# A change to a kernel

A Trainium2 kernel in raw Bass. Each change is traced through the code before it is run; then its result is given, and at the end why.

## The inputs

From the reference program:

~~~python
D_MODEL = 1024
BATCH = 1
SEQ = 512
DEPTH = 2
HEAD_DIM = 64
ROPE_THETA = 10000.0
EPS = 1e-6
NEG_INF = -1e30
Q_BLOCK = 128
MLA_HEADS = 8
MLA_Q_RANK = 256
MLA_KV_RANK = 128
MLA_NOPE_DIM = 64
MLA_ROPE_DIM = 32
MLA_V_DIM = 64
DIL_PATTERNS = ((128, 1), (512, 4), (2048, 16))
DIL_HEADS_PER_GROUP = 4
DIL_HEADS = DIL_HEADS_PER_GROUP * len(DIL_PATTERNS)
BAND_BLOCK = 128
NA_HEADS = 8
NA_KH = 8
NA_KW = 16
GRID_W = 64
N_BRANCH = 3
D_FF = -(-(8 * D_MODEL) // (3 * 256)) * 256
A_COLS = MLA_Q_RANK + MLA_KV_RANK + MLA_ROPE_DIM
B_COLS = 3 * DIL_HEADS * HEAD_DIM
C_COLS = 3 * NA_HEADS * HEAD_DIM
G_COLS = N_BRANCH * D_MODEL
IN_COLS = A_COLS + B_COLS + C_COLS + G_COLS
IN_SPLITS = (MLA_Q_RANK, MLA_Q_RANK + MLA_KV_RANK, A_COLS, A_COLS + B_COLS, A_COLS + B_COLS + C_COLS)
A_OUT = MLA_HEADS * MLA_V_DIM
B_OUT = DIL_HEADS_PER_GROUP * HEAD_DIM
C_OUT = NA_HEADS * HEAD_DIM
N_MIXERS = 2
N_RET = (DEPTH + 1) // 2
N_LRU = DEPTH // 2
RET_HEADS = D_MODEL // 256
def setup_inputs(seed=0):
    out = dict(first_inputs(seed))
    for name, value in second_inputs(seed + 1).items():
        if name != "x":
            out[name + "_2"] = value
    return out
def setup_inputs(seed=0):
    import zlib
    import numpy as np
    out = dict(_drawn_inputs(seed))
    spreads = {}
    factors = {'g_mix': 7.623, 'g_q': 8.0, 'g_kv': 8.0, 'lru_gate_b_2': 23.541, 'g_ffn': 3.283}
    for name, (base, spread) in spreads.items():
        noise = np.random.default_rng([zlib.crc32(name.encode()), seed]).standard_normal(out[name].shape)
        drawn = base * np.exp(spread * noise) if base else spread * noise
        out[name] = __import__('jax').numpy.asarray(drawn.astype(out[name].dtype))
    for name, factor in factors.items():
        out[name] = (out[name] * factor).astype(out[name].dtype)
    return out
~~~

## The kernel

This version passes the check below. Parts that the changes do not touch are left out, as marked.

~~~python
import concourse.bass as bass
from concourse import mybir
import numpy as np
from contextlib import ExitStack
F32 = mybir.dt.float32
F32R = mybir.dt.float32r
BF16 = mybir.dt.bfloat16
ALU = mybir.AluOpType
ACT = mybir.ActivationFunctionType
AX = mybir.AxisListType
NT = 8
S = 512
# ... lines 13 to 17 left out
EPS = 1e-6
MLA_SCALE = 96.0 ** -0.5
A0, B0, C0, G0 = 0, 416, 2720, 4256
BPERM = list(range(0, 16)) + list(range(32, 48)) + list(range(16, 32)) + list(range(48, 64))
SWAP = list(range(16, 32)) + list(range(0, 16))
# ... lines 23 to 67 left out
    def wait_ge(self, sem, *event):
        key = (sem,) + event
        at = self.book.level.get(key, 0)
        least = max(self.carried, self.book.halved.get(key, -1))
        self.weights(at, least)
        self.carried = least
        self.level = max(self.level, at)
        if self.sems is not None:
            n = self.book.number[key]
            if self.passed.get(sem, 0) < n:
                self.e.wait_ge(self.sems[sem], n)
                self.passed[sem] = n
    def tell(self, sem, *event, by=1):
        self.count[sem] = n = self.count.get(sem, 0) + by
        for one in (event if isinstance(event[0], tuple) else (event,)):
            key = (sem,) + one
            assert self.sems is None or self.book.number[key] >= n, key
            self.book.number[key] = max(n, self.book.number.get(key, 0))
            self.book.level[key] = self.level
            self.book.halved[key] = max(self.carried, self.next - 1)
        self.last = (sem, n)
        return (self.sems[sem] if self.sems is not None else None), by
# ... lines 90 to 100 left out
def part(ap, i, n=512):
    return ap[:, n * i:n * (i + 1)]
# ... lines 103 to 121 left out
class Mem:
    def __init__(self, nc, ctx, A):
        self.nc, self.A = nc, A
        self.bank = [ctx.enter_context(nc.psum_tensor(f"bank{i}", [128, 512], F32))[:, :] for i in range(8)]
# ... lines 126 to 137 left out
        self.ident = self.place("ident", o, 128)
        self.cols = self.place("cols", o + 128, NCOL)
# ... lines 140 to 147 left out
        self.ones, self.neg1, self.gel, self.negh, self.vtmp = cut(1), cut(1), cut(1), cut(12), cut(12)
        self.rcol, self.r1col, self.r2col, self.hcol = cut(4), cut(4), cut(4), cut(4)
        self.mn, self.den, self.rd, self.lnb = cut(8), cut(8), cut(8), cut(4)
        self.mv, self.qcol, self.bst, self.sp4 = cut(8), cut(8), cut(24), cut(12)
        self.sp2, self.hgr, self.hgi = self.col("a_param"), self.col("gb_r"), self.col("gb_i")
        o = (o + 15) // 16 * 16
        self.rrow = self.place("rrow", o, 512)
# ... lines 155 to 170 left out
    def T(self, name, off, n=1.0, dt=F32):
        return self.place(name, self.PB + int(off * 512), int(n * 512) * (2 if dt == BF16 else 1), dt)
    def block1(self):
        T, R = self.T, F32R
        self.acc = [T(f"acc{i}", i) for i in range(8)]
        self.ya = T("yah", 8, 4, R), T("yal", 12, 4, R)
        self.yb = T("ybh", 16, 2, R), T("ybl", 18, 2, R)
        self.yc = T("ych", 8, 4, R), T("ycl", 12, 4, R)
# ... lines 179 to 185 stand in the diff
        self.m_zkv = (T("m_zkvh", 50, 1, R), T("m_zkvl", 51, 1, R))
        self.m_p = [T(f"m_p{i}", o) for i, o in enumerate((52, 53, 54, 59))]
        self.m_t, self.m_kf = T("m_t", 55), T("m_kf", 56)
        self.sqkv, self.sqb = self.m_yt, T("sqb", 58)
# ... lines 190 to 215 left out
        T, R = self.T, F32R
# ... lines 217 to 238 left out
class Pe(Line):
    def __init__(self, *args):
        super().__init__(*args)
        self.tenant, self.chunk, self.pos, self.turn = {}, -1, 8, {}
        self.book.plan = []
    def mm(self, out, l, r, start, stop, inside=False):
        return self.e.matmul(out, l, r, start=start, stop=stop, skip_group_check=inside)
    def tr(self, out, in_):
        return self.e.transpose(out, in_, self.m.ident)
    def claim(self, b, sem, *event):
        if b in self.tenant:
            self.wait_ge(*self.tenant[b])
        self.tenant[b] = (sem,) + event
        return self.m.bank[b]
# ... lines 253 to 262 left out
        key = (c,) if c else (c, self.pos // 4)
# ... lines 264 to 273 left out
    def tile(self, n, k, K, x, desc, b, free):
        w = self.take([desc(n, k)])
        out = self.claim(b, *free) if k == 0 else self.m.bank[b]
        xh = x[0](k)
        self.wait_ge("wh", *w[3])
        self.mm(out, w[1], xh, k == 0, False)
        self.mm(out, w[1], x[1](k), False, False)
        self.wait_ge("wl", *w[3])
        t = self.mm(out, w[2], xh, False, k == K - 1)
        said = self.spent(w) + ([("acc",) + n] if k == K - 1 else [])
        if said:
            t.then_inc(*self.tell("mm", *said))
    def group(self, tiles, K, x, desc, banks, frees, extra={}, ks=None):
        for k in ks or range(K):
            for n, b, free in zip(tiles, banks, frees):
                self.tile(n, k, K, x, desc, b, free)
            if k in extra:
                extra[k]()
    def steps(self, n, K, x, desc, b, free):
# ... lines 293 to 309 stand in the diff
            if k in extra:
                extra[k]()
    def halves(self, tiles, K, x, desc, banks, frees, extra={}, one_bank=True):
        kept = []
        if self.pos % 8 + len(tiles) * K > 8 * RING:
            self.skip()
        for h in range(2):
            c = slice(256 * h, 256 * h + 256)
            for k in range(K):
                for i, n in enumerate(tiles):
# ... lines 320 to 326 left out
                    xh = x[0](k, h)
# ... lines 328 to 340 left out
    def z(self, *N):
        m = self.m
        def hi(k):
            self.wait_ge("zh", *N, k)
            return m.zh[k]
        def lo(k):
            self.wait_ge("zl", *N, k)
            return m.zl[k]
        return hi, lo
# ... lines 350 to 354 left out
        def lo(k, h):
            self.wait_ge("zl", *N, k, h)
            return m.zl[k][:, 256 * h:256 * h + 256]
        return hi, lo
    def z_whole(self):
        return lambda k: self.m.zh[k], lambda k: self.m.zl[k]
    def z_tokens(self):
        return lambda k, t: part(self.m.zh[k], t, 128), lambda k, t: part(self.m.zl[k], t, 128)
# ... lines 363 to 368 left out
    def sums(self, ps, at, src, start):
        for r in range(4):
            first = start and r == 0
            i = self.mm(ps[:, at + r:at + r + 1], part(src, r, 128), self.m.ones, first, first or r == 3, not first)
        return i
    def rows(self, b, col):
# ... lines 375 to 383 stand in the diff
        return go
    def spread(self, N):
        def go():
            self.claim(7, "rr", *N)
            self.wait_ge("pw", *N)
            self.wait_ge("idn", "ident")
            self.rows(7, self.m.rcol).then_inc(*self.tell("st", "rows", *N))
        return go
# ... lines 392 to 405 left out
    def ahead(self):
        self.weights(self.level + 2 - self.lead)
# ... lines 408 to 410 left out
    def cp(self, out, in_, scale=1.0):
        return self.e.activation(out, in_, ACT.Copy, scale=scale)
# ... lines 413 to 418 left out
        for key, sem, cut in pieces(c):
            self.wait_ge(sem, *key)
            self.cp(m.wh[c % RING][:, cut], m.raw[c % RAWS][:, cut]).then_inc(*self.tell("wh", *key))
class Dve(Splitter):
    def tt(self, out, a, b, op):
        return self.e.tensor_tensor(out, a, b, op)
    def ts(self, out, a, s1, s2, op0, op1):
        return self.e.tensor_scalar(out, a, s1, s2, op0, op1)
    def stt(self, out, a, s, b, op0, op1):
        return self.e.scalar_tensor_tensor(out, a, s, b, op0, op1)
    def lo(self, out, src, hi):
        return self.e.tensor_tensor(out, src, b32(hi), ALU.subtract)
# ... lines 431 to 436 left out
        for key, sem, cut in pieces(c):
# ... lines 438 to 440 left out
class Pool(Line):
    def tt(self, out, a, b, op):
        return self.e.tensor_tensor(out, a, b, op)
    def ts(self, out, a, s1, s2, op0, op1):
        return self.e.tensor_scalar(out, a, s1, s2, op0, op1)
# ... lines 446 to 455 left out
        for key, sem, cut in pieces(c):
# ... lines 457 to 465 left out
def scalar_x(L, N, i, g, also=None):
# ... lines 467 to 475 left out
        L.fn(m.sp if i else m.sqb, x, ACT.Square, scale=also[:, i:i + 1]).then_inc(*L.tell("cp", "sqb", *N, i))
def vector_x(L, N, i, g, also=False):
# ... lines 478 to 490 left out
def vector_stat(L, N):
    m = L.m
    L.wait_ge("st", "stat", *N)
    L.ts(m.vtmp[:, 0:4], m.bank[6][:, 0:4], 1.0 / 1024, EPS, ALU.mult, ALU.add).then_inc(*L.tell("rv", *N))
def gpsimd_stat(L, N):
    m = L.m
    L.wait_ge("rv", *N)
    L.rsqrt(m.rcol, m.vtmp[:, 0:4], 4).then_inc(*L.tell("pw", *N))
def scalar_rows(L, N):
    L.wait_ge("st", "rows", *N)
    L.cp(L.m.rrow, L.m.bank[7]).then_inc(*L.tell("rr", *N))
def sync_start(L):
    m, A = L.m, L.m.A
    L.e.dma_start(m.raw[0][:, 0:512], A["wts"][0][:, 0:512]).then_inc(*L.tell("rawf", 0, 0, by=16))
    L.e.dma_start(m.x[0], A["xT"][:, 0:512]).then_inc(*L.tell("xi0", "x", by=16))
    L.e.dma_start(m.cols, A["cols"]).then_inc(*L.tell("cst", "cols", by=16))
    L.e.dma_start(m.raw[0][:, 512:1024], A["wts"][0][:, 512:1024]).then_inc(*L.tell("raw0", 0, 1, by=16))
    for i in range(1, 8):
        L.e.dma_start(m.x[i], part(A["xT"], i)).then_inc(*L.tell(f"xi{i}", "x", by=16))
        if i == 1:
            L.e.dma_start(m.raw[1], A["wts"][1]).then_inc(*L.tell("raw1", 1, by=16))
        if i == 5:
            L.e.dma_start(m.ident, A["ident"]).then_inc(*L.tell("idn", "ident", by=16))
    L.loaded = 2
    L.weights(0)
def scalar_start(L):
    g = L.m.col("g_mix0")
    L.lead = 0
    L.weights(0)
    L.wait_ge("cst", "cols")
# ... lines 521 to 524 left out
def vector_start(L):
# ... lines 526 to 531 left out
    L.wait_ge("cst", "cols")
    for i in range(8):
        L.weights(i // 2)
        L.wait_ge(f"xi{i}", "x")
        vector_x(L, ("mix", 0), i, m.col("g_mix0"))
def gpsimd_start(L):
# ... lines 538 to 558 stand in the diff
    v12 = m.b_v12[p].rearrange("p (r c) -> p r c", r=4)
    L.wait_ge("pw", "mix", l)
    for r in rs:
        c = m.rcol[:, r:r + 1]
        L.wait_ge("mm", "acc", "bv", l, p, r)
        ps = m.bank[BV_BANK[p][r]]
        L.cp(v0[:, r, :, 0:64], ps[:, 0:128].rearrange("p (h d) -> p h d", h=2), c)
        L.cp(v12[:, r, :], ps[:, 128:384], c).then_inc(*L.tell("hi", "bv", l, p, r))
def vector_bv(L, l, p, rs=range(4)):
    m = L.m
    v0 = m.b_v0[p].rearrange("p (r h d) -> p r h d", r=4, h=2)
    for r in rs:
        L.wait_ge("hi", "bv", l, p, r)
        ps = m.bank[BV_BANK[p][r]]
        L.lo_scaled(v0[:, r, :, 64:128], ps[:, 0:128].rearrange("p (h d) -> p h d", h=2), m.rcol[:, r:r + 1],
                    v0[:, r, :, 0:64]).then_inc(*L.tell("lo", "bv", l, p, r))
def scalar_b(L, n):
    _, l, p, g, w = n
    L.wait_ge("mm", "acc", *n)
# ... lines 578 to 584 stand in the diff
    L.wait_ge("cp", *n)
    L.wait_ge("ev", *L.turned)
    L.e.stream_shuffle(m.m_sh, m.b_qk[p][2 * g + w], SWAP).then_inc(*L.tell("ev", "shift", *n))
    L.wait_ge("ev", "shift", *n)
    L.tt(m.m_sh, m.m_sh, m.b_rs, ALU.mult).then_inc(*L.tell("ev", "sin", *n))
def gpsimd_b(L, n):
    _, l, p, g, w = n
    x = L.m.b_qk[p][2 * g + w]
    L.wait_ge("ev", "shift", *n)
    L.wait_ge("ev", "b_tab", l)
    L.tt(x, x, L.m.b_rc, ALU.mult).then_inc(*L.tell("pl", *n))
def vector_b_add(L, n):
    _, l, p, g, w = n
    x = L.m.b_qk[p][2 * g + w]
    L.wait_ge("pl", *n)
# ... lines 600 to 632 stand in the diff
    for t in range(4):
        ps, cs = L.claim(V_BANK[t], "lo", "mv", l, t), slice(128 * t, 128 * t + 128)
        L.wait_ge("wh", *w[3])
        L.mm(ps, zh[:, cs], w[1], True, False)
        L.mm(ps, zl[:, cs], w[1], False, False)
# ... lines 638 to 643 stand in the diff
    scalar_rows(L, N)
# ... lines 645 to 719 stand in the diff
        L.wait_ge("hi", "mv", l, t)
        L.lo(vv[:, t, :, 64:128], m.bank[V_BANK[t]].rearrange("p (h d) -> p h d", h=8), vv[:, t, :, 0:64]).then_inc(
            *L.tell("lo", "mv", l, t))
    L.ahead()
# ... lines 724 to 747 stand in the diff
    L.wait_ge("lo", "zkv", l)
    ps = L.claim(k_bank(p), "lo", "k", l, 2 * p)
    L.wait_ge("wh", *w[3])
    L.mm(ps, w[1], zh, True, False)
    L.mm(ps, w[1], zl, False, False)
    L.wait_ge("wl", *w[3])
    L.mm(ps, w[2], zh, False, True).then_inc(*L.tell("mm", ("acc", "k", l, p), *L.spent(w)))
def scalar_k_even(L, l, p):
    m = L.m
    L.wait_ge("mm", "acc", "k", l, p)
    if p:
        L.wait_ge("lo", "k", l, 2 * p - 1)
        L.wait_ge("qk", "mla", l, 8 * p - 5)
    L.cp(m.m_kf[0:64], m.bank[k_bank(p)][64:128]).then_inc(*L.tell("cp", "kf", l, p))
    L.cp(m.m_k[0][0][0:64], m.bank[k_bank(p)][0:64]).then_inc(*L.tell("hi", "k", l, 2 * p))
def vector_k_even(L, l, p):
    m = L.m
    L.wait_ge("hi", "k", l, 2 * p)
    L.lo(m.m_k[0][1][0:64], m.bank[k_bank(p)][0:64], m.m_k[0][0][0:64]).then_inc(*L.tell("lo", "k", l, 2 * p))
def scalar_k_odd(L, l, p):
    m = L.m
    if p:
        L.wait_ge("qk", "mla", l, 8 * p - 1)
    L.wait_ge("cp", "kf", l, p)
    L.cp(m.m_k[1][0][0:64], m.m_kf[0:64]).then_inc(*L.tell("hi", "k", l, 2 * p + 1))
def vector_k_odd(L, l, p):
    m = L.m
    L.wait_ge("hi", "k", l, 2 * p + 1)
    L.lo(m.m_k[1][1][0:64], m.m_kf[0:64], m.m_k[1][0][0:64]).then_inc(*L.tell("lo", "k", l, 2 * p + 1))
def tensor_q(L, l, h):
    m = L.m
    rp = [h * 96 + 64 + d for d in range(32)]
    cols = [h * 96 + d for d in range(64)] + rp + rp[16:] + rp[:16]
    ps = L.claim(q_bank(h), "ev", "q", l, h)
    for k in range(2):
# ... lines 783 to 790 left out
        said = L.spent(w) + ([("acc", "q", l, h)] if k else [])
        if said:
            i.then_inc(*L.tell("mm", *said))
        yield
def vector_q_turn(L, l, h):
# ... lines 796 to 802 stand in the diff
    L.wait_ge("ev", "q", l, h)
    if h > 1:
        L.wait_ge("qk", "mla", l, 4 * h - 5)
    L.cp(m.m_q[h % 2][0], m.m_qf).then_inc(*L.tell("hi", "q", l, h))
def gpsimd_q(L, l, h):
    m = L.m
    L.wait_ge("hi", "q", l, h)
    L.tt(m.m_q[h % 2][1], m.m_qf, b32(m.m_q[h % 2][0]), ALU.subtract).then_inc(*L.tell("pl", "ql", l, h))
def scalar_exp(L, i, P, src, *key):
    m, c = L.m, i % 8
    L.fn(P, src, ACT.Exp, scale=-1.0, bias=m.mn[:, c:c + 1], accum_out=m.den[:, c:c + 1]).then_inc(*L.tell("ex", *key, i))
# ... lines 814 to 817 left out
def gpsimd_div(L, i, P, *key):
    m, c = L.m, i % 8
    L.wait_ge("rc", *key, i)
    L.ts(P, P, m.rd[:, c:c + 1], 1.0, ALU.mult, ALU.mult).then_inc(*L.tell("sc", *key, i))
# ... lines 822 to 830 left out
def vector_y_add(L, yt, yf, h, *key, view=None, oview=None):
# ... lines 832 to 837 left out
    L.tt(o, y, t, ALU.add).then_inc(*L.tell("ev", "y", *key, h))
def scalar_y(L, yf, hi, i, at, *key):
    L.wait_ge("ev", "y", *key, 2 * i + 1)
    L.cp(part(hi, at), yf).then_inc(*L.tell("hi", "y", *key, i))
def y_low(key, i):
    return ("pl" if key[0] == "mla" else "lo", "y") + key + (i,)
def vector_y(L, yf, hi, lo, i, at, *key):
    L.wait_ge("hi", "y", *key, i)
    L.lo(part(lo, at), yf, part(hi, at)).then_inc(*L.tell("lo", "y", *key, i))
def gpsimd_y(L, yf, hi, lo, i, at, *key):
# ... lines 848 to 853 stand in the diff
    def fill():
        for g, w in MLA_FILL:
            n = ("b", l, 0, g, w)
            yield from L.steps(n, 8, L.z_whole(), b_desc, 0, ("cp",) + n)
# ... lines 858 to 861 left out
    def unit(i):
        if 3 <= i < 35:
            j = i - 3
            ps = L.claim(turn_bank(j), "lo", "pt", "mla", l, j)
            L.wait_ge("sc", "mla", l, j)
            for kt in range(4):
                t = L.tr(ps[:, 128 * kt:128 * kt + 128], m.m_p[j % 4][:, 128 * kt:128 * kt + 128])
            t.then_inc(*L.tell("tp", "mla", l, j))
        if i < 32:
            h, qt = divmod(i, 4)
            L.wait_ge("pl", "ql", l, h)
            L.wait_ge("lo", "k", l, h)
            L.wait_ge("lo", "kr", l, h % 2)
# ... lines 875 to 878 left out
            L.mm(ps, ql[:, cs], kh, False, True).then_inc(*L.tell("qk", "mla", l, i))
        if i >= 6 and i % 2 == 0:
# ... lines 881 to 884 left out
            L.wait_ge("lo", "pt", "mla", l, 2 * hb + 1)
# ... lines 886 to 891 left out
            t.then_inc(*L.tell("pv", ("mla", l, hb), *([("mla", l, "y", h)] if half else [])))
# ... lines 893 to 903 left out
def scalar_mla(L, l):
    m = L.m
    L.lead = 0
    for i in range(41):
# ... lines 908 to 911 left out
        if 3 <= i < 35:
            j = i - 3
            hb = j // 2
            L.wait_ge("tp", "mla", l, j)
            if hb > 1:
                L.wait_ge("pv", "mla", l, hb - 2)
            L.cp(f4(m.m_pt[hb % 2][0])[:, :, 128 * (j % 2):128 * (j % 2) + 128], f4(m.bank[turn_bank(j)])).then_inc(
                *L.tell("hi", "pt", "mla", l, j))
        if i < 32:
            L.wait_ge("mn", "mla", l, i)
            if i > 3:
                L.wait_ge("tp", "mla", l, i - 4)
# ... lines 924 to 933 left out
def vector_mla(L, l):
    m = L.m
    L.lead = 0
    for i in range(38):
        if i < 32:
            c = i % 8
            L.wait_ge("qk", "mla", l, i)
            L.e.tensor_reduce(m.mn[:, c:c + 1], m.bank[4 + i % 2], AX.X, ALU.min).then_inc(*L.tell("mn", "mla", l, i))
        if 1 <= i < 33:
            vector_div(L, i - 1, "mla", l)
        if 3 <= i < 35:
# ... lines 945 to 947 left out
            L.wait_ge("hi", "pt", "mla", l, j)
            L.lo(lo, f4(m.bank[turn_bank(j)]), hi).then_inc(*L.tell("lo", "pt", "mla", l, j))
        if i % 4 == 2 and i < 30:
            vector_q_turn(L, l, i // 4 + 1)
        if i >= 9 and i % 4 == 1:
# ... lines 953 to 962 stand in the diff
def gpsimd_mla(L, l):
    m = L.m
    for i in range(41):
        if 1 <= i < 33:
# ... lines 967 to 974 stand in the diff
    pass
def gate_desc(n, k):
    _, l, br, i = n
    o = G0 + 1024 * br + 128 * i
    return ("w_in", (l,), 128 * k, range(o, o + 128))
# ... lines 980 to 989 left out
        return 4, L.tiles_of(m.ya, ("pl", "y", "mla", l, 3))
    if br == 1:
        return 2, L.tiles_of(m.yb, ("lo", "y", "dil", l, 1, 0))
    return 4, L.tiles_of(m.yc, ("lo", "y", "nbr", l, 3))
def tensor_gate(L, l, br, i):
    n = ("g", l, br, i)
    yield from L.steps(n, 8, L.z_whole(), gate_desc, gate_bank(br, i), ("ev",) + n)
def tensor_proj(L, l, br, i):
    K, y = y_of(L, l, br)
    n = ("p", l, br, i)
    yield from L.steps(n, K, y, proj_desc, proj_bank(br, i), ("ev",) + n)
def vector_gate(L, l, br, i):
    m, G = L.m, L.m.g[i % 2]
    L.wait_ge("mm", "acc", "g", l, br, i)
    if br and i > 1:
        L.wait_ge("pl", "acc", l, br, i - 2)
    elif br == 2:
        L.wait_ge("pl", "acc", l, 1, 6 + i)
    L.tt(G, m.bank[gate_bank(br, i)], m.rrow, ALU.mult).then_inc(*L.tell("ev", "g", l, br, i))
# ... lines 1009 to 1011 left out
    L.fn(G, G, ACT.Tanh, scale=0.5).then_inc(*L.tell("th", "g", l, br, i))
# ... lines 1013 to 1039 left out
    ps = L.claim(6 + n % 2, "lo", "cv", l, n)
# ... lines 1041 to 1063 left out
def tensor_dil(L, l, p, extra={}):
# ... lines 1065 to 1082 left out
                yield from L.steps(n, 8, L.z_whole(), b_desc, w, ("cp",) + n)
# ... lines 1084 to 1087 left out
    key = ("dil", l, p)
# ... lines 1089 to 1139 left out
    key = ("dil", l, p)
    L.lead = 1
# ... lines 1142 to 1157 left out
    L.lead = 0
# ... lines 1159 to 1185 left out
    key = ("dil", l, p)
    L.lead = 1
# ... lines 1188 to 1212 left out
    L.lead = 0
# ... lines 1214 to 1250 left out
    key = ("dil", l, p)
# ... lines 1252 to 1270 left out
    yield from L.steps(n, 8, L.z_whole(), c_desc, c_bank(p, w), ("ev",) + n)
# ... lines 1272 to 1298 left out
    L.e.tensor_copy(m.c_kf[:, 512:640], m.c_kf[:, 0:128]).then_inc(*L.tell("ev", "ckf", l, p))
# ... lines 1300 to 1323 left out
    key = ("nbr", l)
# ... lines 1325 to 1378 left out
    key = ("nbr", l)
    L.lead = 1
# ... lines 1381 to 1383 left out
    L.lead = 0
# ... lines 1385 to 1407 left out
def vector_nbr(L, l):
    m = L.m
    key = ("nbr", l)
    L.lead = 1
# ... lines 1412 to 1416 left out
    L.lead = 0
    for it in range(21):
        if it < 16:
            for i in (2 * it, 2 * it + 1):
                h, t4 = divmod(i, 4)
                cc, var = i % 8, (0, 1, 1, 2)[t4]
# ... lines 1423 to 1455 left out
    key = ("nbr", l)
# ... lines 1457 to 1493 left out
    def lo(k):
        L.wait_ge("lo", "mg", l, k)
        return part(m.mgl, k)
# ... lines 1497 to 1502 left out
    L.lead = 1
# ... lines 1504 to 1510 left out
    L.lead = 2
# ... lines 1512 to 1516 left out
    L.lead = 1
# ... lines 1518 to 1526 left out
    L.lead = 2
    vector_residual(L, ("ffn", l), "wo", l, m.col(f"g_ffn{l}"), pair_bank)
def vector_residual(L, N, what, l, g, bank, also=False):
# ... lines 1530 to 1552 left out
    ps = m.bank[f_bank(i, w)]
# ... lines 1554 to 1572 left out
    L.fn(t, a, ACT.Tanh, scale=0.5).then_inc(*L.tell("th", *F, i))
# ... lines 1574 to 1585 left out
    L.lead = 2
# ... lines 1587 to 1593 left out
    L.lead = 2
# ... lines 1595 to 1607 left out
    def lo(k):
        L.wait_ge("lo", *F, k)
        return L.m.ml[k]
# ... lines 1611 to 1619 left out
    F, N, nxt = ("f", l), ("ffn", l), after_ffn1(l)
# ... lines 1621 to 1624 left out
        L.group(n, 8, L.z_whole(), w13_desc, [f_bank(i, w) for w in range(2)], [("ev",) + x for x in n])
# ... lines 1626 to 1693 left out
def ret_wide(base, h):
    def desc(j, k):
# ... lines 1696 to 1711 left out
    def lo(k):
        h, j = divmod(k, 4)
        return part(m.r_ol[h], j)
# ... lines 1715 to 1717 left out
def tensor_ret(L):
    m = L.m
    def squares():
        ps = L.claim(6, "ev", "r2in")
# ... lines 1722 to 1725 left out
    def rows():
        L.claim(7, "rr", "ret")
        L.wait_ge("ev", "rcol")
        L.rows(7, m.rcol).then_inc(*L.tell("st", "rows", "ret"))
        L.claim(4, "cp", "r1")
        L.rows(4, m.r1col).then_inc(*L.tell("st", "r1"))
    def scores(h, kt):
        def go():
# ... lines 1734 to 1738 left out
            for i in range(2):
                qh, ql = [x[:, q0:512] for x in m.r_q[i]]
# ... lines 1741 to 1760 left out
    def turn(h, qt):
        def go():
            L.wait_ge("pl", "rg", h, qt)
            ps = L.claim(near(h) + qt, "lo", "rt", h, qt)
            for j in range(4):
                t = L.tr(ps[:, 128 * j:128 * j + 128], m.r_on[qt][:, 128 * j:128 * j + 128])
            t.then_inc(*L.tell("tp", "ret", h, qt))
        return go
    for h in range(4):
# ... lines 1770 to 1777 left out
        keys = [("rv", h, t) for t in range(4)]
        L.turned(keys, 4, 8, L.z_tokens(), ret_wide(2048, h), [far(h) + t for t in range(4)],
                 [("lo",) + n for n in keys], {4 + kt: scores(h, kt) for kt in range(4)})
        keys = [("rgate", h, t) for t in range(4)]
# ... lines 1782 to 1793 left out
    hi = m.r_oh[h].rearrange("p (j q) -> p j q", j=4)[:, :, 128 * qt:128 * qt + 128]
# ... lines 1795 to 1797 left out
    hi, lo = [x.rearrange("p (j q) -> p j q", j=4)[:, :, 128 * qt:128 * qt + 128] for x in (m.r_oh[h], m.r_ol[h])]
# ... lines 1799 to 1812 left out
        before = ("rq", h) if what == "rk" else ("rk", h - 1) if h > 1 else ("rq", 0)
# ... lines 1814 to 1817 left out
        ps = m.bank[qk_bank(what, h, j)]
# ... lines 1819 to 1899 left out
    L.fn(part(m.r_g, t), m.bank[gate_at(h, t)], ACT.Tanh, scale=m.hcol[:, t:t + 1]).then_inc(*L.tell("th", "rg", h, t))
# ... lines 1901 to 1912 left out
    L.lead = 1
# ... lines 1914 to 1948 left out
    L.lead = 1
# ... lines 1950 to 2026 left out
def sync_ret(L):
    m, A = L.m, L.m.A
# ... lines 2029 to 2040 left out
def tensor_post_pair(L, s, i, K, x, desc, ks=None):
    n = [("m", s, j) for j in (i, i + 1) if j < 7]
    L.group(n, K, x, desc, [POST_BANK[s][j[2]] for j in n], [("ev",) + j for j in n], {}, ks)
def tensor_half(L, s, h):
    m = L.m
    sb, rb = ((6, 7), (4, 5))[h]
    def squares():
        ps = L.claim(sb, "rv", "half", s, h)
# ... lines 2049 to 2055 left out
    def rows():
        ps = L.claim(rb, "ev", "r", s, 7, h)
        L.wait_ge("pw", "half", s, h)
        for r in (2 * h, 2 * h + 1):
            t = L.tr(ps[:, 128 * r:128 * r + 128], m.rcol[:, r:r + 1].to_broadcast([128, 128]))
        t.then_inc(*L.tell("st", "hrows", s, h))
    return squares, rows
def tensor_post(L, s, K, x, desc, start=4):
# ... lines 2064 to 2067 left out
    squares, rows = tensor_half(L, s, 0)
# ... lines 2069 to 2089 left out
    L.lead = 2
# ... lines 2091 to 2094 left out
        L.fn(m.sqt if n else m.sqa, m.bank[POST_BANK[s][n]], ACT.Square, scale=POST_SCALE[s]).then_inc(
            *L.tell("cp", "msq", s, n))
    scalar_m7(L, s, 0)
    L.lead = 1
# ... lines 2099 to 2113 left out
def vector_post(L, s, gname, nxt):
    m = L.m
    g = m.col(gname)
    L.lead = 2
# ... lines 2118 to 2126 left out
    L.lead = 1
    last = nxt is None
    def stat(h):
        c = slice(2 * h, 2 * h + 2)
        L.wait_ge("st", "half", s, h)
        L.ts(m.vtmp[:, c], m.bank[(6, 4)[h]][:, c], 1.0 / 1024, EPS, ALU.mult, ALU.add).then_inc(*L.tell("rv", "half", s, h))
    def z(n, h):
        gn = m.col(nxt)
        L.wait_ge("zh", "z2", s, n, h)
        L.lo_scaled(half(m.zl[n], h), half(m.x2[n], h), gn[:, n:n + 1], half(m.zh[n], h)).then_inc(
            *L.tell("zl", "z2", s, n, h))
# ... lines 2138 to 2176 left out
def tensor_next_stat(L, s):
    m, N = L.m, ("z2", s)
    def squares(h, ns):
# ... lines 2180 to 2197 left out
def tensor_ffn2(L, l):
    F, s, prev = ("f2", l), f"f2{l}", ("ret", "lru")[l]
    squares1, rows1 = tensor_half(L, prev, 1)
    early, late, rows = tensor_next_stat(L, prev)
    first = [F + wi for wi in ((0, 0), (1, 0), (0, 1))]
    banks = [f_bank(n[3], n[2]) for n in first]
# ... lines 2204 to 2211 left out
        L.group(n, 8, L.z_whole(), f2_in_desc, [f_bank(i, w) for w in range(2)], [("ev",) + x for x in n],
                {1: rows} if i == 2 else {})
# ... lines 2214 to 2257 left out
def tensor_lru(L):
# ... lines 2259 to 2262 left out
    early, late, rows = tensor_next_stat(L, prev)
# ... lines 2264 to 2268 left out
    def pair(ns, bank, extra={}):
        L.group(ns, 8, L.z_whole(), lru_desc, [bank(n[1]) for n in ns], [("ev",) + n for n in ns], extra)
# ... lines 2271 to 2343 left out
    L.fn(q, q, ACT.Identity, scale=0.044715 * 0.7978845608028654, bias=m.gel).then_inc(*L.tell("cp", "y3", n))
# ... lines 2345 to 2377 left out
        L.fn(G[2], G[0], ACT.Tanh, scale=C, bias=C).then_inc(*L.tell("th", "t", j))
# ... lines 2379 to 2384 left out
        L.fn(G[3], G[0], ACT.Exp, scale=C, bias=C).then_inc(*L.tell("ex", "x", j))
# ... lines 2386 to 2391 left out
        L.fn(G[3], G[3], ACT.Identity, bias=m.ones).then_inc(*L.tell("cp", "v", j))
# ... lines 2393 to 2420 left out
        L.fn(G[4], G[3], ACT.Identity, scale=-0.5, bias=L.m.neg1).then_inc(*L.tell("cp", "aa", j))
# ... lines 2422 to 2439 left out
        L.e.tensor_tensor_scan(L.m.u_h[i], G[4], G[0], 0.0, ALU.mult, ALU.add).then_inc(*L.tell("ev", "scan", j))
# ... lines 2441 to 2468 left out
    L.lead = 1
# ... lines 2470 to 2511 left out
    L.lead = 1
# ... lines 2513 to 2672 left out
def rope_half(dim, theta):
    pos = np.arange(S, dtype=np.float32)
    inv = np.power(np.float32(theta), -np.arange(0, dim, 2, dtype=np.float32) / np.float32(dim))
    ang = (pos[:, None] * inv[None, :]).astype(np.float32).astype(np.float64)
    return np.cos(ang).T.astype(np.float32), np.sin(ang).T.astype(np.float32)
def in_remainders(a):
    return np.ascontiguousarray(np.concatenate([a[..., q::4] for q in range(4)], axis=-1))
def constants():
# ... lines 2681 to 2687 stand in the diff
    rt = np.stack(rope_half(256, 10000.0))
    i = np.arange(128)
    mask = np.zeros((128, 2304), np.float32)
    for r in range(4):
        for r2 in range(4):
            far = np.abs((4 * i[:, None] + r) - (4 * i[None, :] + r2)) > 64
            mask[:, 512 * r + 128 * r2:512 * r + 128 * r2 + 128] = np.where(far, 1e30, 0.0)
    mask[:, 2048:2176] = np.where(np.abs(i[:, None] - i[None, :]) > 64, 1e30, 0.0)
    mask[:, 2176:2304] = np.where((i[:, None] - i[None, :]) % 4 != 0, 1e30, 0.0)
    h = np.arange(4, dtype=np.float32)
    lg = np.log1p(-np.exp2(np.float32(-5.0) - h)).astype(np.float32).astype(np.float64)
# ... lines 2699 to 2705 stand in the diff
    out = []
    for t in (0, 1, 3):
        cq, rq = 16 * t + q // 8, q % 8
        ck, rk = ((128 * t + x) // 8 - 8) % 64, x % 8
# ... lines 2710 to 2713 left out
    return np.ascontiguousarray(np.concatenate(out, axis=-1))
def columns(v):
    return np.ascontiguousarray(v.reshape(-1, 128).T)
def pack(plan, inputs):
    w = np.zeros((len(plan), 128, 1024), np.float32)
    for c, tiles in enumerate(plan):
        for p, d in enumerate(tiles):
            if d is None:
                continue
            name, lead, row, cols = d
            cols = np.asarray(list(cols))
# ... lines 2725 to 2746 left out
def kernel(**inputs):
# ... lines 2748 to 2752 left out
    A = {}
    for n, v in d.items():
        A[n] = nc.dram_tensor(f"in_{n}", v.shape, _mybir.dt.from_np(v.dtype), kind="ExternalInput").ap()
    A["out"] = nc.dram_tensor("out_0", (128, 8 * S), F32, kind="ExternalOutput").ap()
    with ExitStack() as ctx:
        m = Mem(nc, ctx, A)
        book = numbered(m)
        A["wts"] = nc.dram_tensor("in_wts", (book.chunks, 128, 1024), F32, kind="ExternalInput").ap()
# ... lines 2761 to 2766 left out
~~~

## The check

Each version is built for the chip and then run in the instruction-level simulator with its race detector on. The run must end, and the outputs must be finite and agree with the reference within bounds. A version can fail by a data race, a semaphore race, a deadlock, NaN or inf, wrong values, a read of memory that it has not written, or a refusal by the build. The simulator fills memory that was never written with NaN and refuses most reads of bytes that still belong to an earlier tile.

## Change 1, to the kernel above

~~~diff
--- before.py
+++ after.py
@@ -179,7 +179,7 @@
         self.m_v = T("m_v", 0, 8, R)
         self.m_qf, self.m_yt, self.m_yf, self.m_sh = T("m_qf", 16), T("m_yt", 17), T("m_yf", 18), T("m_sh", 19)
         self.m_pt = [(T("m_pth0", 30, 2, R), T("m_ptl0", 32, 2, R)), (T("m_pth1", 34, 2, R), T("m_ptl1", 36, 2, R))]
-        self.m_kc, self.m_ks = T("m_kc", 34), T("m_ks", 36)
+        self.m_kr = T("m_kr", 34, 2)
         self.m_k = [(T("m_kah", 38, 1, R), T("m_kal", 39, 1, R)), (T("m_kbh", 40, 1, R), T("m_kbl", 41, 1, R))]
         self.m_q = [(T("m_qh0", 42, 1, R), T("m_ql0", 43, 1, R)), (T("m_qh1", 44, 1, R), T("m_ql1", 45, 1, R))]
         self.m_zq = [(T("m_zqh0", 46, 1, R), T("m_zql0", 47, 1, R)), (T("m_zqh1", 48, 1, R), T("m_zql1", 49, 1, R))]
@@ -293,17 +293,18 @@
         for k in range(K):
             self.tile(n, k, K, x, desc, b, free)
             yield
-    def turned(self, keys, nt, K, x, desc, banks, frees, extra={}):
+    def turned(self, keys, nt, K, x, desc, banks, frees, extra={}, width=None):
+        width = width or 128 * nt
         for k in range(K):
             w = self.take([desc(j, k) for j in range(nt)])
             for t in range(4):
-                out = (self.claim(banks[t], *frees[t]) if k == 0 else self.m.bank[banks[t]])[:, 0:128 * nt]
+                out = (self.claim(banks[t], *frees[t]) if k == 0 else self.m.bank[banks[t]])[:, 0:width]
                 xh = x[0](k, t)
                 self.wait_ge("wh", *w[3])
-                self.mm(out, xh, w[1], k == 0, False)
-                self.mm(out, x[1](k, t), w[1], False, False)
+                self.mm(out, xh, w[1][:, 0:width], k == 0, False)
+                self.mm(out, x[1](k, t), w[1][:, 0:width], False, False)
                 self.wait_ge("wl", *w[3])
-                i = self.mm(out, xh, w[2], False, k == K - 1)
+                i = self.mm(out, xh, w[2][:, 0:width], False, k == K - 1)
                 said = (self.spent(w) if t == 3 else []) + ([("acc",) + keys[t]] if k == K - 1 else [])
                 if said:
                     i.then_inc(*self.tell("mm", *said))
@@ -375,9 +376,9 @@
         for r in range(4):
             i = self.tr(self.m.bank[b][:, 128 * r:128 * r + 128], col[:, r:r + 1].to_broadcast([128, 128]))
         return i
-    def stat(self, N):
+    def stat(self, N, b=6):
         def go():
-            ps = self.claim(6, "rv", *N)
+            ps = self.claim(b, "rv", *N)
             self.wait_ge("sq", *N, 7)
             self.wait_ge("ev", "ones")
             self.sums(ps, 0, self.m.sqa, True).then_inc(*self.tell("st", "stat", *N))
@@ -538,21 +539,23 @@
     L.wait_ge("ev", "negh")
 def a_desc(n, k):
     _, l, j = n
-    cols = range(128 * j, 128 * j + 128) if j < 3 else list(range(384, 416)) * 4
-    return ("w_in", (l,), 128 * k, cols)
+    return ("w_in", (l,), 128 * k, range(128 * j, 128 * j + 128))
 def b_desc(n, k):
     _, l, p, g, w = n
     h = 4 * g + 2 * p
     return ("w_in", (l,), 128 * k, [B0 + 768 * w + 64 * hh + d for hh in (h, h + 1) for d in BPERM])
 def bv_desc(l, p):
     def desc(j, k):
+        if j == 3:
+            return ("w_in", (l,), 128 * k, list(range(384, 416)) + [-1] * 96)
         o = B0 + 1536 + (4 * j + 2 * p) * 64
         return ("w_in", (l,), 128 * k, range(o, o + 128))
     return desc
-BV_BANK = ((0, 1, 2, 3), (2, 1, 3, 0))
+BV_BANK = ((3, 4, 5, 6), (2, 1, 3, 0))
 def tensor_bv(L, l, p, extra={}):
     keys = [("bv", l, p, r) for r in range(4)]
-    L.turned(keys, 3, 8, L.z_tokens(), bv_desc(l, p), BV_BANK[p], [("lo",) + n for n in keys], extra)
+    L.turned(keys, 3 if p else 4, 8, L.z_tokens(), bv_desc(l, p), BV_BANK[p], [("lo",) + n for n in keys], extra,
+             384 if p else 416)
 def scalar_bv(L, l, p, rs=range(4)):
     m = L.m
     v0 = m.b_v0[p].rearrange("p (r h d) -> p r h d", r=4, h=2)
@@ -578,7 +581,7 @@
     L.cp(L.m.b_qk[p][2 * g + w], L.m.bank[b_bank(n)], -0.125 if w == 0 else 1.0).then_inc(*L.tell("cp", *n))
 def b_bank(n):
     _, l, p, g, w = n
-    return 4 + w if p == 0 and g == 0 else w if p else 0
+    return (2, 7)[w] if p == 0 and g == 0 else w if p else 0
 def vector_b_shift(L, n):
     _, l, p, g, w = n
     m = L.m
@@ -600,33 +603,40 @@
     L.wait_ge("ev", "sin", *n)
     L.tt(x, x, L.m.m_sh, ALU.add).then_inc(*L.tell("ev", *n))
     L.turned = n
-V_BANK = (5, 0, 1, 3)
+V_BANK = (6, 3, 7, 1)
+KR_BANK = 4
 def k_bank(p):
-    return 1 if p else 6
+    return 1 if p else 0
 def q_bank(h):
-    return 2 if h else 7
+    return 2 if h else 1
 def tensor_mix(L, l):
     m, N = L.m, ("mix", l)
-    a = [("a", l, j) for j in range(4)]
-    L.group(a, 8, L.z(*N), a_desc, range(4), [("ev",) + n for n in a])
-    b = [("b", l, 0, 0, w) for w in range(2)]
-    L.group(b, 8, L.z_whole(), b_desc, (4, 5), [("cp",) + n for n in b], {1: L.stat(N), 4: L.spread(N)})
+    a = [("a", l, j) for j in range(3)]
+    L.group(a, 8, L.z(*N), a_desc, range(3), [("ev",) + n for n in a])
     def squares():
-        ps = L.claim(6, "rv", "q", l)
+        ps = L.claim(7, "rv", "q", l)
         L.wait_ge("sq", "q", l)
         L.wait_ge("cp", "sqq", l, 2)
         L.sums(ps, 0, m.sqa, True)
         L.sums(ps, 4, m.sqkv, False).then_inc(*L.tell("st", "q", l))
     def rows():
         L.wait_ge("pw", "q", l)
-        L.claim(5, "ev", "nkv", l)
-        L.rows(5, m.qcol[:, 4:8]).then_inc(*L.tell("st", "rkv", l))
-        L.claim(4, "ev", "nq", l, 1)
-        L.rows(4, m.qcol[:, 0:4]).then_inc(*L.tell("st", "rq", l))
+        L.claim(0, "ev", "nkv", l)
+        L.rows(0, m.qcol[:, 4:8]).then_inc(*L.tell("st", "rkv", l))
+        L.claim(1, "ev", "nq", l, 1)
+        L.rows(1, m.qcol[:, 0:4]).then_inc(*L.tell("st", "rq", l))
+    tensor_bv(L, l, 0, {0: L.stat(N, 7), 2: L.spread(N), 5: squares, 6: rows})
     def first_q():
         for _ in tensor_q(L, l, 0):
             pass
-    tensor_bv(L, l, 0, {2: squares, 4: rows, 5: lambda: tensor_k(L, l, 0), 6: first_q})
+    def turn():
+        ps = L.claim(KR_BANK, "lo", "kr", l, 1)
+        L.wait_ge("ev", "kr", l)
+        for r in range(4):
+            t = L.tr(part(ps, r, 128), part(m.m_kr, 4 + r, 128))
+        t.then_inc(*L.tell("tp", "kr", l))
+    b = [("b", l, 0, 0, w) for w in range(2)]
+    L.group(b, 8, L.z_whole(), b_desc, (2, 7), [("cp",) + n for n in b], {0: lambda: tensor_k(L, l, 0), 1: first_q, 3: turn})
     w = L.take([("w_ukv", (l,), 0, [h * 128 + 64 + d for h in (2 * j, 2 * j + 1) for d in range(64)]) for j in range(4)])
     zh, zl = m.m_zkv
     L.wait_ge("lo", "zkv", l)
@@ -638,6 +648,8 @@
         L.wait_ge("wl", *w[3])
         i = L.mm(ps, zh[:, cs], w[2], False, True)
         i.then_inc(*L.tell("mm", ("acc", "mv", l, t), *(L.spent(w) if t == 3 else [])))
+def key_turn(m):
+    return [part(m.m_kr, i, 128).rearrange("p (r d) -> p r d", r=4) for i in range(4)]
 def scalar_mix(L, l):
     m, N = L.m, ("mix", l)
     L.lead = 1
@@ -645,75 +657,90 @@
     for j in range(3):
         L.wait_ge("ev", "a", l, j)
         L.fn((m.sqa, m.sqt, m.sqkv)[j], m.m_p[j], ACT.Square).then_inc(*L.tell("cp", "sqq", l, j))
-    for w in range(2):
-        scalar_b(L, ("b", l, 0, 0, w))
     L.ahead()
-    L.wait_ge("ev", "kr", l)
-    for i in range(2):
-        L.cp(m.m_k[i][0][64:128], m.m_qf[64:128]).then_inc(*L.tell("hi", "kr", l, i))
     L.wait_ge("ev", "nkv", l)
     L.cp(m.m_zkv[0], m.m_p[2], m.col(f"g_kv{l}")).then_inc(*L.tell("hi", "zkv", l))
     for i in range(2):
         L.wait_ge("ev", "nq", l, i)
         L.cp(m.m_zq[i][0], m.m_p[i], m.col(f"g_q{l}")[:, i:i + 1]).then_inc(*L.tell("hi", "zq", l, i))
+    L.ahead()
+    scalar_bv(L, l, 0)
+    L.ahead()
     scalar_k_even(L, l, 0)
     scalar_k_odd(L, l, 0)
     scalar_q(L, l, 0)
-    scalar_bv(L, l, 0)
+    L.ahead()
+    L.wait_ge("tp", "kr", l)
+    for i in range(2):
+        L.cp(m.m_k[i][0][64:128], m.bank[KR_BANK][64:128]).then_inc(*L.tell("hi", "kr", l, i))
+    L.ahead()
+    for w in range(2):
+        scalar_b(L, ("b", l, 0, 0, w))
     L.ahead()
     vv = m.m_v.rearrange("p (t h d) -> p t h d", t=4, h=8)
     for t in range(4):
         L.wait_ge("mm", "acc", "mv", l, t)
         L.cp(vv[:, t, :, 0:64], m.bank[V_BANK[t]].rearrange("p (h d) -> p h d", h=8)).then_inc(*L.tell("hi", "mv", l, t))
     L.ahead()
+def vector_kr(L, l):
+    m = L.m
+    co, si, x, y = key_turn(m)
+    L.wait_ge("kct", "k", l)
+    L.wait_ge("pw", "mix", l)
+    for r in range(4):
+        L.wait_ge("mm", "acc", "bv", l, 0, r)
+        i = L.ts(x[:, r, :], m.bank[BV_BANK[0][r]][:, 384:416], m.rcol[:, r:r + 1], 1.0, ALU.mult, ALU.mult)
+    i.then_inc(*L.tell("ev", "krx", l))
+    L.wait_ge("ev", "krx", l)
+    L.tt(y[:, :, 0:16], x[:, :, 16:32], si[:, :, 0:16], ALU.mult)
+    L.tt(y[:, :, 16:32], x[:, :, 0:16], si[:, :, 16:32], ALU.mult).then_inc(*L.tell("ev", "krs", l))
+    L.wait_ge("ev", "krs", l)
+    L.tt(x, x, co, ALU.mult).then_inc(*L.tell("ev", "krc", l))
+    L.wait_ge("ev", "krc", l)
+    four = [128, 4, 4, 32]
+    L.tt(m.m_kr[:, 512:1024].rearrange("p (r f d) -> p r f d", r=4, f=4), y.unsqueeze(2).to_broadcast(four),
+         x.unsqueeze(2).to_broadcast(four), ALU.add).then_inc(*L.tell("ev", "kr", l))
 def vector_mix(L, l):
     m, N = L.m, ("mix", l)
     L.lead = 1
-    vector_stat(L, N)
+    L.wait_ge("st", "stat", *N)
+    L.ts(m.vtmp[:, 0:4], m.bank[7][:, 0:4], 1.0 / 1024, EPS, ALU.mult, ALU.add).then_inc(*L.tell("rv", *N))
     L.wait_ge("rr", *N)
-    for j in range(4):
+    for j in range(3):
         L.wait_ge("mm", "acc", "a", l, j)
-        L.tt(m.m_p[j] if j < 3 else m.m_qf, m.bank[j], m.rrow, ALU.mult).then_inc(*L.tell("ev", "a", l, j))
+        L.tt(m.m_p[j], m.bank[j], m.rrow, ALU.mult).then_inc(*L.tell("ev", "a", l, j))
     L.wait_ge("cp", "sqq", l, 1)
     L.tt(m.sqa, m.sqa, m.sqt, ALU.add).then_inc(*L.tell("sq", "q", l))
     L.ahead()
-    L.wait_ge("ev", "a", l, 3)
-    L.wait_ge("kct", "k", l)
-    L.e.stream_shuffle(m.m_sh, m.m_qf, SWAP).then_inc(*L.tell("ev", "krs", l))
     L.wait_ge("tab", "b", l)
     L.tt(m.b_rc, m.b_rc, m.rrow, ALU.mult)
     L.tt(m.b_rs, m.b_rs, m.rrow, ALU.mult).then_inc(*L.tell("ev", "b_tab", l))
-    L.wait_ge("ev", "krs", l)
-    L.tt(m.m_sh, m.m_sh, m.m_ks, ALU.mult).then_inc(*L.tell("ev", "krm", l))
-    L.wait_ge("pl", "kr", l)
-    L.wait_ge("ev", "krm", l)
-    L.tt(m.m_qf, m.m_qf, m.m_sh, ALU.add).then_inc(*L.tell("ev", "kr", l))
-    L.turned = ("kr", l)
-    vector_b_shift(L, ("b", l, 0, 0, 0))
+    L.turned = ("b_tab", l)
     L.ahead()
     L.wait_ge("st", "q", l)
-    L.ts(m.vtmp[:, 0:4], m.bank[6][:, 0:4], 1.0 / 256, EPS, ALU.mult, ALU.add)
-    L.ts(m.vtmp[:, 4:8], m.bank[6][:, 4:8], 1.0 / 128, EPS, ALU.mult, ALU.add).then_inc(*L.tell("rv", "q", l))
-    vector_b_add(L, ("b", l, 0, 0, 0))
-    vector_b_shift(L, ("b", l, 0, 0, 1))
-    for i in range(2):
-        L.wait_ge("hi", "kr", l, i)
-        L.lo(m.m_k[i][1][64:128], m.m_qf[64:128], m.m_k[i][0][64:128]).then_inc(*L.tell("lo", "kr", l, i))
-    vector_b_add(L, ("b", l, 0, 0, 1))
+    L.ts(m.vtmp[:, 0:4], m.bank[7][:, 0:4], 1.0 / 256, EPS, ALU.mult, ALU.add)
+    L.ts(m.vtmp[:, 4:8], m.bank[7][:, 4:8], 1.0 / 128, EPS, ALU.mult, ALU.add).then_inc(*L.tell("rv", "q", l))
     L.wait_ge("st", "rkv", l)
-    L.tt(m.m_p[2], m.m_p[2], m.bank[5], ALU.mult).then_inc(*L.tell("ev", "nkv", l))
+    L.tt(m.m_p[2], m.m_p[2], m.bank[0], ALU.mult).then_inc(*L.tell("ev", "nkv", l))
     L.wait_ge("st", "rq", l)
     for i in range(2):
-        L.tt(m.m_p[i], m.m_p[i], m.bank[4], ALU.mult).then_inc(*L.tell("ev", "nq", l, i))
+        L.tt(m.m_p[i], m.m_p[i], m.bank[1], ALU.mult).then_inc(*L.tell("ev", "nq", l, i))
     L.wait_ge("hi", "zkv", l)
     L.lo_scaled(m.m_zkv[1], m.m_p[2], m.col(f"g_kv{l}"), m.m_zkv[0]).then_inc(*L.tell("lo", "zkv", l))
     for i in range(2):
         L.wait_ge("hi", "zq", l, i)
         L.lo_scaled(m.m_zq[i][1], m.m_p[i], m.col(f"g_q{l}")[:, i:i + 1], m.m_zq[i][0]).then_inc(*L.tell("lo", "zq", l, i))
+    L.ahead()
+    vector_kr(L, l)
+    vector_bv(L, l, 0)
+    L.ahead()
     vector_k_even(L, l, 0)
     vector_k_odd(L, l, 0)
     vector_q_turn(L, l, 0)
-    vector_bv(L, l, 0)
+    L.ahead()
+    for i in range(2):
+        L.wait_ge("hi", "kr", l, i)
+        L.lo(m.m_k[i][1][64:128], m.bank[KR_BANK][64:128], m.m_k[i][0][64:128]).then_inc(*L.tell("lo", "kr", l, i))
     L.ahead()
     vv = m.m_v.rearrange("p (t h d) -> p t h d", t=4, h=8)
     for t in range(4):
@@ -724,24 +751,18 @@
 def gpsimd_mix(L, l):
     m = L.m
     gpsimd_stat(L, ("mix", l))
-    L.wait_ge("ev", "krs", l)
-    L.wait_ge("kct", "k", l)
-    L.tt(m.m_qf, m.m_qf, m.m_kc, ALU.mult).then_inc(*L.tell("pl", "kr", l))
-    gpsimd_b(L, ("b", l, 0, 0, 0))
     L.wait_ge("rv", "q", l)
     L.rsqrt(m.qcol, m.vtmp[:, 0:8], 8).then_inc(*L.tell("pw", "q", l))
-    gpsimd_b(L, ("b", l, 0, 0, 1))
     gpsimd_q(L, l, 0)
 def sync_mix(L, l):
     m, A = L.m, L.m.A
     L.after(("nbr", l - 1), "act", "dve", "pe")
-    L.e.dma_start(m.m_t, A["mla_tab"][0]).then_inc(*L.tell("rct", "t", l, by=16))
+    L.e.dma_start(m.m_t, A["mla_tab"]).then_inc(*L.tell("rct", "t", l, by=16))
     L.e.dma_start(m.b_rc, A["b_tab"][0]).then_inc(*L.tell("tab", "b", l, by=16))
     L.e.dma_start(m.b_rs, A["b_tab"][1]).then_inc(*L.tell("tab", "b", l, by=16))
     if l:
         L.wait_ge("xx", "mix", l, 7)
-    L.e.dma_start(m.m_kc, A["mla_tab"][1]).then_inc(*L.tell("kct", "k", l, by=16))
-    L.e.dma_start(m.m_ks, A["mla_tab"][2]).then_inc(*L.tell("kct", "k", l, by=16))
+    L.e.dma_start(m.m_kr[:, 0:256], A["key_tab"]).then_inc(*L.tell("kct", "k", l, by=16))
 def tensor_k(L, l, p):
     zh, zl = L.m.m_zkv
     w = L.take([("w_ukv", (l,), 0, [h * 128 + d for h in (2 * p, 2 * p + 1) for d in range(64)])])
@@ -796,7 +817,8 @@
     m = L.m
     L.wait_ge("mm", "acc", "q", l, h)
     L.wait_ge("rct", "t", l)
-    L.wait_ge(*(("pl", "ql", l, h - 1) if h else ("lo", "kr", l, 1)))
+    if h:
+        L.wait_ge("pl", "ql", l, h - 1)
     L.tt(m.m_qf, m.bank[q_bank(h)], m.m_t, ALU.mult).then_inc(*L.tell("ev", "q", l, h))
 def scalar_q(L, l, h):
     m = L.m
@@ -848,6 +870,7 @@
     L.wait_ge("hi", "y", *key, i)
     L.tt(part(lo, at), yf, b32(part(hi, at)), ALU.subtract).then_inc(*L.tell("pl", "y", *key, i))
 MLA_FILL = [(g, w) for g in (1, 2) for w in range(2)]
+B_TURN = {3: (0, 0), 7: (0, 1), 11: (1, 0), 19: (1, 1), 27: (2, 0), 35: (2, 1)}
 def tensor_mla(L, l):
     m = L.m
     vv = m.m_v.rearrange("p (t h d) -> p t h d", t=4, h=8)
@@ -953,10 +976,10 @@
             vector_y_add(L, m.m_yt, m.m_yf, (i - 9) // 4, "mla", l)
         if i % 8 == 1 and 1 < i < 32:
             vector_k_odd(L, l, i // 8)
-        if i > 8 and i % 8 == 3:
-            vector_b_shift(L, ("b", l, 0) + MLA_FILL[i // 8 - 1])
-        if i > 8 and i % 8 == 4:
-            vector_b_add(L, ("b", l, 0) + MLA_FILL[i // 8 - 1])
+        if i in B_TURN:
+            vector_b_shift(L, ("b", l, 0) + B_TURN[i])
+        if i - 1 in B_TURN:
+            vector_b_add(L, ("b", l, 0) + B_TURN[i - 1])
         if i % 8 == 4 and i < 28:
             vector_k_even(L, l, i // 8 + 1)
         L.ahead()
@@ -967,8 +990,8 @@
             gpsimd_div(L, i - 1, m.m_p[(i - 1) % 4], "mla", l)
         if i % 4 == 2 and i < 30:
             gpsimd_q(L, l, i // 4 + 1)
-        if i > 8 and i % 8 == 3:
-            gpsimd_b(L, ("b", l, 0) + MLA_FILL[i // 8 - 1])
+        if i in B_TURN:
+            gpsimd_b(L, ("b", l, 0) + B_TURN[i])
         if i >= 16 and i % 8 == 0:
             gpsimd_y(L, m.m_yf, *m.ya, (i - 16) // 8, (i - 16) // 8, "mla", l)
 def sync_mla(L, l):
@@ -2681,7 +2704,8 @@
     c, s = rope_half(32, 10000.0)
     cc, ss = np.concatenate([c, c]), np.concatenate([-s, s])
     one = np.ones((64, S), np.float32)
-    mla = np.stack([np.concatenate([one, cc, ss]) * np.float32(-MLA_SCALE), np.tile(cc, (4, 1)), np.tile(ss, (4, 1))])
+    mla = np.concatenate([one, cc, ss]) * np.float32(-MLA_SCALE)
+    key = np.concatenate([in_remainders(x).reshape(32, 4, 128).transpose(2, 1, 0).reshape(128, 128) for x in (cc, ss)], axis=1)
     c, s = rope_half(64, 10000.0)
     bt = np.stack([np.tile(np.concatenate([c[:16], c[:16], c[16:], c[16:]]), (2, 1)),
                    np.tile(np.concatenate([-s[:16], s[:16], -s[16:], s[16:]]), (2, 1))])
@@ -2699,7 +2723,7 @@
     rel = np.arange(512)[None, :] - i[:, None]
     dec = np.stack([np.where(rel >= 0, np.exp(np.maximum(rel, 0) * g), 0.0) / 16.0 for g in lg]).astype(np.float32)
     mla, bt = in_remainders(mla), in_remainders(bt)
-    return {"ident": np.eye(128, dtype=np.float32), "mla_tab": mla, "b_tab": bt, "ret_tab": rt,
+    return {"ident": np.eye(128, dtype=np.float32), "mla_tab": mla, "key_tab": np.ascontiguousarray(key), "b_tab": bt, "ret_tab": rt,
             "b_mask": (mask.view(np.uint32) >> 16).astype(np.uint16), "decay": dec}
 def neighbour_bias(rpb):
     q, x = np.arange(128)[:, None], np.arange(256)[None, :]
~~~

### Trace

1. The hunks in order.
- `m_kc`/`m_ks` (offsets 34, 36) become `m_kr` (34, two units, 1024 columns).
- `turned` gains `width`; `stat` gains bank `b`.
- `a_desc` drops j=3; `bv_desc` gains j=3. `BV_BANK[0]` = (3,4,5,6), width 416.
- `b_bank` is 2/7, `V_BANK` (6,3,7,1), `KR_BANK` 4, `k_bank(0)` 0, `q_bank(0)` 1.
- `tensor_mix` is reordered: a, bv with extras, b with extras including `turn`, then v.
- `scalar_mix` and `vector_mix` are reordered, `gpsimd_mix` only loses its kr and b calls; `vector_kr` is new.
- The DMAs load `mla_tab` whole and `key_tab` into `m_kr[:, 0:256]`.
- `vector_q_turn` loses the `lo kr` wait for h=0. `B_TURN` moves the first two b rotations into MLA. The host tables change.

2. `m_kr` spans 34 to 36. It overlaps `m_pth1` (34 to 36), and `m_ptl1` starts at 36. ACT first writes `m_pt[1]` at hb=1, j=2, after `wait_ge("tp","mla",l,2)`. The `turn` transposes that read `m_kr` are earlier on PE, and the Trainium skill's TensorE page says matmuls complete in program order. DVE's own uses precede `ev kr`, on which PE waits. For l=1 the DMA waits `xx mix 1 7`, and DVE writes columns 256 to 1023 only after `kct`. The earlier owner of unit 35 is in lines left out; no printed line conflicts.

3. Weights. Group a takes 3*8 = 24 tiles, which is three whole chunks. bv takes 4*8 = 32, four chunks. For j=3 the descriptor holds 32 real columns and 96 of -1. In `pack`, the treatment of -1 is in left-out lines; as a numpy index it is in range. Those columns are 416 to 511, and `w[1][:, 0:416]` excludes them from each product. For p=1, nt=3 and width 384, as before. Each output is 1664 bytes, inside one 2 KiB bank.

4. Bank claims on PE:
- bank 7: stat (released by `rv mix`), spread (`rr`), squares (`rv q`), b w=1 (`cp`), v t=2.
- bank 0: a0 (`ev a 0`), rows nkv (`ev nkv`), k0 (`lo k 0`).
- bank 1: a1, rows nq (`ev nq 1`), q0 (`ev q 0`), v t=3.
- bank 2: a2, then b w=0.
- banks 3 to 6: bv (`lo bv r`), then v t=1 in 3, kr in 4, v t=0 in 6.

Every change of tenant goes through `claim`. `vector_kr` reads columns 384:416 on DVE before `vector_bv`, so `lo bv r` also covers that read. Readers name the same banks: `vector_mix` reads 7 for both statistics, 0 for nkv, 1 for nq. This closes write-against-read reuse.

5. Is there a cycle? PE at `turn` (after b k=3) needs `ev kr`. DVE gets there after lo zq, which needs `hi zq`, which needs `ev nq`, which needs `st rq` issued at bv k=6. `vector_kr` needs the four bv accumulations, all before group b. `first_q` at b k=1 needs `lo zq`, earlier on DVE than kr. `tensor_k` needs `lo zkv`, likewise. ACT issues bv, k, q, then `tp kr`, then the b copies; q needs `ev q` from DVE, which precedes DVE's wait for `hi kr`. PE's v t=2 needs `cp b w=1`, whose matmuls have ended and which ACT reaches before mv. The chain ends. Weight splitting follows the levels recorded in `book`, so new orders are renumbered in the same way.

6. `vector_kr` hazards. Four `ts` write x, the fourth increments `krx`, then DVE waits for it. Two `tt` write y and `krs` is awaited before x is overwritten. `krc` is awaited before the last add. Who writes the tables? `key_tab` is DMAed to columns 0:256 and `kct` reaches its full 16 per layer before the reads. x = 256:384, y = 384:512, output 512:1024; `part(m.m_kr, 4 + r, 128)` starts at 512+128r. All read columns are written. The final add has free shape 4x4x32 on each operand, three free dimensions, within DVE's 3-D patterns, and both SBUF inputs start at partition 0.

7. Values. `key` turns [32,512] into [32,4,128], then [128,4,32]: partition is the token within remainder r, matching `z_tokens` and `rcol[:, r]`. The result is x*cc + swapped x*ss with ss = [-s, s], the formula of the removed shuffle. Four copies of 32 transpose to rows 32f+d; rows 64:128 hold two copies, as q's rows [cc part, swapped ss part] need. `mla` keeps ones, cc, ss times the scale, then `in_remainders`; its shape [128,512] fits `m_t`.

8. The removed `lo kr` wait guarded `m_qf`, which kr formerly used. kr now lives in `m_kr`, so the first writer of `m_qf` is `vector_q_turn` itself. `gpsimd_q` still guards later heads.

9. `B_TURN`. At i=3 DVE shifts (0,0) after `cp` and `ev b_tab` (via `L.turned`). gpsimd at i=3 first divides score 2, whose `rc` DVE issued earlier in the same trip, then multiplies. DVE at i=4 adds. At i=7 the shift waits for the i=4 add, so `m_sh` is free. At i=35 the add falls at 36, inside `range(38)`. Trips 11, 19, 27, 35 carry (1,0), (1,1), (2,0), (2,1), matching the old `MLA_FILL` indices.

10. Are there same-bank accesses without order? `vector_kr` reads bank 3+r after `acc bv r`, and `scalar_bv` reads the same bank after the same event; nothing orders ACT against DVE there. Likewise, after `hi kr 0` DVE reads bank 4 while ACT's i=1 copy still reads it. All four are reads. The Trainium skill's PSUM page says read against read on one bank and quadrant also raises a collision on silicon. No data hazard exists: the bytes are stable, and the next writer waits for `lo`, which follows both readers. Whether the simulator's detector reports read pairs is not settled by any printed line.

11. Weighing. Bank turnover, table layout, dependencies and cycles all close. The riskiest new accesses are the paired reads in step 10. As data accesses they are closed by `lo bv` and `lo kr`, leaving a bank conflict only if reads are counted. The forecast is a pass, with that conflict as the main alternative.

Verdict before the run: it passes the check (chance of passing: 66 in 100).

### Result

The version failed with a data race.

~~~text
PsumBankConflict: PSUM bank conflict (core 0): DVE READ(bank3) and the earlier Activation READ(bank3) both use PSUM bank 3, partitions 0-31, and nothing orders them: the earlier instruction is Activation instruction #35 and engine DVE is only synchronized with Activation instructions through #33.
Prior Instruction I-18108 : ACT Activation out=[dt.float32@b_v120_set:[[1024, 128], [1, 256]]] in=[dt.float32@bank3_set+128:[[512, 128], [1, 256]], 0, dt.float32@small_set+27:[[128, 128], [1, 1]], 0] func=ActivationFunctionType.Copy  update:S[hi]++1
Current Instruction I-22227 : DVE TensorScalarPtr wait:S[mm]>=9 out=[dt.float32@m_kr_set+256:[[1024, 128], [1, 32]]] in=[dt.float32@bank3_set+384:[[512, 128], [1, 32]], dt.float32@small_set+27:[[128, 128], [1, 1]], 1] op0=AluOpType.mult reverse0=False op1=AluOpType.mult reverse1=False apply_transpose=False is_tensor_scalar_addr=False is_scalar_tensor_tensor=False is_tensor_tensor_scan=False negate_second_output=False 
~~~

## Trying a fix

Step 10 found it: ACT's instruction #35 copies `bank3_set+128` into `b_v120_set` in `scalar_bv`, while `vector_kr`'s `L.ts` into `m_kr_set+256`, waiting only for `mm` at 9, reads `bank3_set+384`. That step's `KR_BANK` pair has the same gap and needs the same cure.

~~~diff
--- before.py
+++ after.py
@@ -689,5 +689,5 @@
     L.wait_ge("pw", "mix", l)
     for r in range(4):
-        L.wait_ge("mm", "acc", "bv", l, 0, r)
+        L.wait_ge("hi", "bv", l, 0, r)
         i = L.ts(x[:, r, :], m.bank[BV_BANK[0][r]][:, 384:416], m.rcol[:, r:r + 1], 1.0, ALU.mult, ALU.mult)
     i.then_inc(*L.tell("ev", "krx", l))
@@ -740,5 +740,5 @@
     L.ahead()
     for i in range(2):
-        L.wait_ge("hi", "kr", l, i)
+        L.wait_ge("hi", "kr", l, 1)
         L.lo(m.m_k[i][1][64:128], m.bank[KR_BANK][64:128], m.m_k[i][0][64:128]).then_inc(*L.tell("lo", "kr", l, i))
     L.ahead()
~~~

`hi bv` is told by the second ACT copy of each bank, itself after the `mm` event, so DVE reads last. ACT reaches `scalar_bv` without needing `vector_kr`, so no cycle arises. Waiting for `hi kr 1` puts both ACT reads of bank 4 before DVE's. The weight splits may move with the earlier wait, though `vector_bv` already made it. The larger risk is a hidden fault, such as an unseen earlier owner of unit 35. Chance of passing: 82 in 100.

The patched version passed the check.

The pass confirms that bank 3 to 6 reads by DVE are now ordered behind ACT's copies; the patched version was not run on a chip. It cures the fault and gives up only the overlap of those reads. The bank 4 hunk was never tested alone, so no run shows that the check demands it; the page's rule does, since `hi kr 0` alone leaves DVE's first read unordered against ACT's second copy.

## Why change 1 failed

The deciding rule, read against read on one bank and quadrant, is in the message and in the Trainium skill's PSUM page. That page measures error 1004 and mostly wrong data for ScalarE and VectorE reads that overlap in time, disjoint columns included. A chip run could therefore give wrong values. Before the change, `vector_bv` waited for `hi bv`, and both engines read the key rows from `m.m_qf` in SBUF.

The trace in hindsight. Step 10 found both pairs: "nothing orders ACT against DVE there", and the bank 4 pair. It also cited the page rule that reads collide. It then set the rule aside with "No data hazard exists: the bytes are stable" and left the detector's view open. Stable bytes are not the test, because the page says colliding readers mostly get wrong data.

Step 11 repeats the error: `lo bv` and `lo kr` order the next writer after the readers, and never one reader against the other. Step 4's "closes write-against-read reuse" holds but covers only that.

The code showed the contrast. `vector_bv` waits for `hi bv`, told by ACT's last copy of the bank, before it reads. The removed key lines read `m.m_qf[64:128]` in SBUF, where these two readers, ACT and DVE, need no order. The bank 4 pair, which the message does not reach, is absent from the patched version, which waits for `hi kr 1` first.

To carry over. When a change lets two engines access one PSUM bank in the same quadrant, check that a wait orders the two accesses against each other, even if both are reads and their columns are disjoint; a wait on the matmul that both readers share does not order them.
